# A change to a kernel

A Trainium2 kernel in Tile. Each change is traced through the code before it is run; then its result is given, and at the end why.

## The inputs

From the reference program:

~~~python
D_MODEL = 1024
BATCH = 1
SEQ = 256
DEPTH = 1
HEAD_DIM = 128
MOBA_HEADS = 6
MOBA_BLOCK = 256
MOBA_TOPK = 3
MOBA_QCHUNK = 32
GMLP_GROUPS = 6
GMLP_GROUP_DIM = 128
GMLP_CHUNK = 128
XATTN_HEADS = 4
MEM_LEN = 256
ROPE_THETA = 500000.0
ROT_DIM = HEAD_DIM // 4
EPS = 1e-6
A_WIDTH = MOBA_HEADS * HEAD_DIM
B_WIDTH = GMLP_GROUPS * GMLP_GROUP_DIM
C_WIDTH = XATTN_HEADS * HEAD_DIM
IN_SPLITS = (A_WIDTH, A_WIDTH, A_WIDTH, A_WIDTH, B_WIDTH, B_WIDTH, B_WIDTH, C_WIDTH, C_WIDTH, D_MODEL, D_MODEL, D_MODEL)
IN_WIDTH = 4 * A_WIDTH + 3 * B_WIDTH + 2 * C_WIDTH + 3 * D_MODEL
kernel_name = "hybrid_moba_gmlp_xattn_gated_layer"
_drawn_inputs = setup_inputs
def setup_inputs(seed: int = 0) -> dict:
    key = jax.random.key(seed)
    ks = jax.random.split(key, 16)
    f32 = jnp.float32
    def nrm(k, shape, fan_in):
        return jax.random.normal(k, shape, f32) * (fan_in ** -0.5)
    def gain(k, shape):
        return 1.0 + 0.1 * jax.random.normal(k, shape, f32)
    return {
        "x": jax.random.normal(ks[0], (BATCH, SEQ, D_MODEL), f32),
        "mem": jax.random.normal(ks[1], (BATCH, MEM_LEN, D_MODEL), f32),
        "norm_g": gain(ks[2], (DEPTH, D_MODEL)),
        "mem_norm_g": gain(ks[3], (DEPTH, D_MODEL)),
        "final_norm_g": gain(ks[4], (D_MODEL,)),
        "w_in": nrm(ks[5], (DEPTH, D_MODEL, IN_WIDTH), D_MODEL),
        "w_mem_kv": nrm(ks[6], (DEPTH, D_MODEL, 2 * C_WIDTH), D_MODEL),
        "gmlp_ln_g": gain(ks[7], (DEPTH, B_WIDTH)),
        "w_spatial": nrm(ks[8], (DEPTH, GMLP_GROUPS, GMLP_CHUNK, GMLP_CHUNK), GMLP_CHUNK),
        "b_spatial": gain(ks[9], (DEPTH, GMLP_GROUPS, GMLP_CHUNK)),
        "w_branch_a": nrm(ks[10], (DEPTH, A_WIDTH, D_MODEL), A_WIDTH),
        "w_branch_b": nrm(ks[11], (DEPTH, B_WIDTH, D_MODEL), B_WIDTH),
        "w_branch_c": nrm(ks[12], (DEPTH, C_WIDTH, D_MODEL), C_WIDTH),
        "w_out": nrm(ks[13], (DEPTH, D_MODEL, D_MODEL), D_MODEL),
    }
def setup_inputs(seed=0):
    import zlib
    import numpy as np
    out = dict(_drawn_inputs(seed))
    spreads = {}
    factors = {'mem_norm_g': 8.0, 'gmlp_ln_g': 2.676, 'b_spatial': 4.25}
    for name, (base, spread) in spreads.items():
        noise = np.random.default_rng([zlib.crc32(name.encode()), seed]).standard_normal(out[name].shape)
        drawn = base * np.exp(spread * noise) if base else spread * noise
        out[name] = __import__('jax').numpy.asarray(drawn.astype(out[name].dtype))
    for name, factor in factors.items():
        out[name] = (out[name] * factor).astype(out[name].dtype)
    return out
~~~

## The kernel

This version passes the check below. Parts that the changes do not touch are left out, as marked.

~~~python
from contextlib import ExitStack
import numpy as np
import concourse.bass as bass
import concourse.tile as tile
from concourse import mybir
from concourse._compat import with_exitstack
from concourse.masks import make_identity
F32 = mybir.dt.float32
F32R = mybir.dt.float32r
BF16 = mybir.dt.bfloat16
AF = mybir.ActivationFunctionType
OP = mybir.AluOpType
AX = mybir.AxisListType
PSUM = bass.MemoryType.PSUM
D = 1024
S = 256
KD = D // 128
HA, GB, HC = 6, 6, 4
AW, BW, CW = 768, 768, 512
EPS = 1e-6
SCALE = 128 ** -0.5
NEG = -3.0e38
CH = 1024
# ... lines 24 to 37 stand in the diff
PLAN = plan()
PE, DVE, ACT, POOL, QUEUE = range(5)
class Units:
    def __init__(self, start, ahead, margin):
        self.t, self.ahead, self.margin = [start] * 5, ahead, margin
        self.todo, self.end = [], {}
    def add(self, name, e, us, fn, after=(), first=False, wait=0.0, due=10 ** 6):
        self.todo.insert(0 if first else len(self.todo), (name, e, us, fn, tuple(after), wait, due))
    def chain(self, name, *parts, after=(), due=10 ** 6, first=False):
        for i, (e, us, fn) in enumerate(parts):
            n = name if i == len(parts) - 1 else f"{name}.{i}"
            self.add(n, e, us, fn, after, due=due[i] if isinstance(due, list) else due, first=first)
            after = [n]
    def run(self, e, us, ready=0.0):
        self.t[e] = max(self.t[e], ready) + us
        if e == POOL:
            self.t[DVE] += 0.4 * us
        return self.t[e]
    def ready(self, after):
        return max([self.end[a] for a in after], default=0.0) + 0.1
    def fits(self, u, i, pe, now):
        name, e, us, fn, after, wait, due = u
# ... lines 60 to 68 left out
    def slot(self, i, pe):
        now, u = self.t[PE], True
        while u:
            if pe:
                now = self.t[PE]
            u = next((u for u in self.todo if self.fits(u, i, pe, now)), None)
            if u:
                self.todo.remove(u)
                name, e, us, fn, after, wait, due = u
                at = self.ready(after)
# ... lines 79 to 85 stand in the diff
    act = ctx.enter_context(tc.tile_pool(name="act", bufs=1))
    wts = ctx.enter_context(tc.tile_pool(name="wts", bufs=1))
    work = ctx.enter_context(tc.tile_pool(name="work", bufs=2))
    psum = ctx.enter_context(tc.tile_pool(name="psum", bufs=1, space=PSUM))
    V = {}
    def slot_tile(name, shape, tag, dt=F32):
        V[name] = act.tile(shape, dt, name=name, tag=tag)
        return V[name]
    def pair(name, tag, n):
        t = slot_tile(name, [128, n, 2, S], tag, F32R)
        V[name + "h"], V[name + "l"] = t[:, :, 0, :], t[:, :, 1, :]
        return V[name + "h"], V[name + "l"]
    def bank():
        return psum.tile([128, 512], F32, name="aux", tag="aux", bufs=4)
    def acc_bank():
        return psum.tile([128, 512], F32, name="acc", tag="acc", bufs=4)
# ... lines 102 to 105 left out
    RAW, SPL, LEAD = 3, 4, 3
    raw, hi, lo = {}, {}, {}
    def raw_alloc(j):
        raw[j] = wts.tile([128, PIECE], F32, name="raw", tag="raw", bufs=RAW)
    def load_part(j, a, b):
        src = bass.AP(tensor=w.tensor, offset=w.offset + j * 128 * PIECE + a, ap=[[PIECE, 128], [1, b - a]])
        nc.sync.dma_start(raw[j][:, a:b], src)
    def load(j):
        raw_alloc(j)
        parts = 2 if 20 <= j < 31 else 1
        for i in range(parts):
            load_part(j, i * PIECE // parts, (i + 1) * PIECE // parts)
    def split_alloc(c):
        hi[c] = wts.tile([128, CH], F32R, name="hi", tag="hi", bufs=SPL)
        lo[c] = wts.tile([128, CH], F32R, name="lo", tag="lo", bufs=SPL)
# ... lines 121 to 131 left out
    def split2(src, dh, dl):
        nc.scalar.activation(dh, src, AF.Copy)
        nc.vector.tensor_tensor(dl, src, dh.bitcast(F32), OP.subtract)
    XW = S + 512
    st = [act.tile([128, NG + 4 * XW], F32, name="st0", tag="p1"), act.tile([128, 4 * XW], F32, name="st1", tag="p2")]
    gain = st[0][:, 0:NG]
    gains = const.tile([128, NG], F32, name="gains")
    def st_k(k, a, b):
        o = (NG if k < 4 else 0) + (k % 4) * XW
        return st[k // 4][:, o + a:o + b]
    def load_st(queue, k, a, b):
# ... lines 143 to 152 stand in the diff
        load_st(nc.sync, k, 0, b)
        if b < XW:
            load_st(nc.scalar, k, b, XW)
# ... lines 156 to 166 stand in the diff
    make_identity(nc, ident)
    nc.gpsimd.memset(eps, EPS)
    nc.gpsimd.tensor_copy(ones, nc.const_aps.tensor(1.0, (128, 128), F32))
    nc.scalar.preload_act_table(AF.Sqrt)
    warm = nc.const_aps.tensor(1.0, (128, 512), BF16)
# ... lines 172 to 178 stand in the diff
        return V["j" + name]
    rstd = const.tile([128, 2], F32, name="rstd")
    rstm = const.tile([128, 2], F32, name="rstm")
# ... lines 182 to 189 stand in the diff
            (DVE, 0.2, lambda: nc.vector.reciprocal(dst, rt))
    def rms_diag(r, name):
        bc["d" + name] = dg = work.tile([128, 2, 2, 128], F32R, name="dg", tag="jt", bufs=3)
        for t in range(2):
            nc.vector.tensor_scalar(dg[:, 0, t, :], ident, r[:, t:t + 1], None, op0=OP.mult)
            nc.vector.scalar_tensor_tensor(dg[:, 1, t, :], ident, r[:, t:t + 1], dg[:, 0, t, :].bitcast(F32),
                                           op0=OP.mult, op1=OP.subtract)
    def rms_bcast(name):
        bc["p" + name] = bank()
# ... lines 199 to 201 left out
    def rms_out(name):
        bc[name] = work.tile([128, S], F32, name="bc", tag="ssq", bufs=2)
        nc.scalar.activation(bc[name], bc["p" + name][:, 0:S], AF.Copy)
    def rms_all(name, r):
        return (DVE, 1.2, lambda: rms_diag(r, name)), (PE, 0.24, lambda: rms_bcast(name)), \
            (ACT, 0.4, lambda: rms_out(name))
    def gain_hi(src, g, dh):
        nc.scalar.activation(dh, src, AF.Copy, scale=g)
    def gain_lo(src, g, dh, dl):
        nc.vector.scalar_tensor_tensor(dl, src, g, dh.bitcast(F32), op0=OP.mult, op1=OP.subtract)
# ... lines 212 to 227 stand in the diff
    for name, g in PLAN:
        if name in TOK:
            chunks += [("tok", name, g * 512, 2 * i) for i in range(4)]
        else:
            chunks.append(("fea", name, g))
    n_in = len(chunks)
    for half in range(2):
        chunks += [("br", half, i) for i in range(KD)]
    n_br = len(chunks)
# ... lines 237 to 241 left out
    acc = {}
    U = Units(4.5, 2.5, 0.8)
    now = [0]
    def mm3(p, s_hi, s_lo, m_hi, m_lo, first, last):
        nc.tensor.matmul(p, s_hi, m_hi, start=first, stop=False)
        nc.tensor.matmul(p, s_hi, m_lo, start=False, stop=False)
        nc.tensor.matmul(p, s_lo, m_hi, start=False, stop=last)
    def scaled_lo(dl, p, f, dh):
        nc.vector.scalar_tensor_tensor(dl, p, f, dh.bitcast(F32), op0=OP.mult, op1=OP.subtract)
    def sub_lo(dl, p, dh):
        nc.vector.tensor_tensor(dl, p, dh.bitcast(F32), OP.subtract)
    def later(name, e, us, fn, *args, after=(), due=10 ** 6):
        U.add(name, e, us, lambda: fn(*args), after=list(after) + [f"c{now[0]}"], first=True, due=due)
# ... lines 255 to 269 stand in the diff
                                         wt[c][:, i * 512 + a:i * 512 + b], start=k + n == 0,
                                         stop=k == KD - 1 and n == len(parts) - 1)
                continue
            for t in range(2):
# ... lines 274 to 281 stand in the diff
                slot_tile(f"sigs{g}", [128, (1, 1, 3, 0, 0, 1)[g], 2, 512], ("sg0", "sg1", "p1", "", "", "p2")[g])
            sig[g] = V["sigs2"][:, g - 2] if 1 < g < 5 else V[f"sigs{g}"][:, 0]
            for t in range(2):
                nc.scalar.activation(sig[g][:, t, :], acc[name, o][t], AF.Sigmoid if g > 1 else AF.Copy)
                U.run(ACT, 0.62, U.end[f"c{c}"])
            if g < 2:
# ... lines 288 to 317 stand in the diff
        p = acc_bank()
        pa, pb = p[:, 0:S], p[:, S:2 * S]
        long = [(p, hi[c][:, hsl(k)], src[:, k].rearrange("p a s -> p (a s)")) for k in range(KD)]
        short = [(pa, lo[c][:, hsl(k)], src[:, k, 0, :]) for k in range(KD)]
        passes = long[:-1] + short + long[-1:]
        for i, (o, wt, m) in enumerate(passes):
            nc.tensor.matmul(o, wt, m, start=i == 0, stop=i == len(passes) - 1)
        def join(dst):
            nc.scalar.activation(dst, pa, AF.Copy)
            U.end[f"e{c}"] = U.run(ACT, 0.4, U.end[f"c{c}"])
            later(f"{name}{h}", DVE, 0.42, lambda: nc.vector.tensor_tensor(dst, dst, pb, OP.add), after=[f"e{c}"],
                  due=c + 1)
        if name in ("q", "k"):
            if name == "q" and h == 0:
# ... lines 332 to 354 stand in the diff
            join(V["ub"][:, h, :])
        elif name in ("ga", "gc"):
            if h == 0:
                slot_tile(name, [128, HA if name == "ga" else HC, S], name)
            join(V[name][:, h, :])
# ... lines 360 to 371 left out
    def setup_consts():
# ... lines 373 to 375 left out
        nc.gpsimd.affine_select(out=mask[:, 128:256], in_=mask[:, 128:256], pattern=[[-1, 128]], base=0,
                                channel_multiplier=1, compare_op=OP.is_ge, fill=NEG)
    def rows(a, n):
        return bass.AP(tensor=a.tensor, offset=a.offset, ap=[[0, 128], [1, n]])
    def setup_gmlp():
        nc.sync.dma_start(wsp, w_sp)
        nc.sync.dma_start(bsb.rearrange("p g t -> p (g t)"), rows(b_sp, BW))
        slot_tile("lng", [128, BW], "lng")
        nc.sync.dma_start(V["lng"], rows(ln_g, BW))
# ... lines 385 to 429 stand in the diff
            nc.sync.dma_start(*((own, part) if back else (part, own)))
    def rope_pair(r):
        x, sh = (V["mid"][:, HC - 1, i * S:i * S + S] for i in range(2))
        nc.vector.stream_shuffle(sh, x, [(i + 16) % 32 for i in range(32)])
        nc.vector.tensor_tensor(sh, sh, trig[:, 1, :], OP.mult)
        nc.vector.tensor_tensor(x, x, trig[:, 0, :], OP.mult)
        nc.vector.tensor_tensor(x, x, sh, OP.add)
    def turn_rows(dst, src, a):
        for b in range(4):
            nc.vector.transpose(dst(slice(32 * b, 32 * b + 32), slice(32 * a, 32 * a + 32)),
                                src(slice(32 * a, 32 * a + 32), slice(32 * b, 32 * b + 32)))
    TURN = (2, 3)
    def transpose4(p, blocks):
        for j, src in enumerate(blocks):
            nc.tensor.transpose(p[:, hsl(j)], src, ident)
    ST = {}
    def softmax_max(mx):
        nm = work.tile([128, 2], F32, name="nm", tag="nm", bufs=4)
        nc.vector.tensor_scalar(nm, mx, -SCALE, None, op0=OP.mult)
        return nm
    def softmax_exp(kind, h):
        nm, srcs = ST[kind + "m", h]
        sm = work.tile([128, 2], F32, name="sm", tag="sm", bufs=4)
        p = work.tile([128, 512], F32, name="p", tag="p", bufs=3)
        off = [0, srcs[0].shape[-1], srcs[0].shape[-1] + srcs[1].shape[-1]]
        for t in range(2):
            nc.scalar.activation(p[:, off[t]:off[t + 1]], srcs[t], AF.Exp, bias=nm[:, t:t + 1], scale=SCALE,
                                 accum_out=sm[:, t:t + 1])
        ST[kind, h] = (p, sm, off)
    def softmax_sum(kind, h):
        ST[kind + "r", h] = work.tile([128, 2], F32, name="rc", tag="rc", bufs=3)
        nc.vector.reciprocal(ST[kind + "r", h], ST[kind, h][1])
    def softmax_norm(kind, h):
        p, _, off = ST[kind, h]
        for t in range(2):
            pt = p[:, off[t]:off[t + 1]]
            nc.scalar.activation(pt, pt, AF.Copy, scale=ST[kind + "r", h][:, t:t + 1])
    def a_split_hi(h):
        qk = V["qk"][:, h].rearrange("p a s -> p (a s)")[:, 128:512]
        qh, ql = (work.tile([128, 384], F32R, name=n, tag=n, bufs=2) for n in ("qh", "ql"))
        nc.scalar.activation(qh, qk, AF.Copy)
        ST["q", h] = (qk, qh, ql)
    def a_split_lo(h):
        qk, qh, ql = ST["q", h]
        sub_lo(ql, qk, qh)
    def a_scores(h):
        q = V["qk"][:, h]
        _, qh, ql = ST["q", h]
        ST["as", h] = ps = bank()
        nc.tensor.matmul(ps[:, 0:128], q[:, 0, 0:128], q[:, 1, 0:128], start=True, stop=True)
        mm3(ps[:, 128:384], qh[:, 0:128], ql[:, 0:128], qh[:, 128:384], ql[:, 128:384], True, True)
    def a_max(h):
        ps = ST["as", h]
        sc = work.tile([128, 384], F32, name="sc", tag="sc", bufs=2)
        mx = work.tile([128, 2], F32, name="mx", tag="mx", bufs=3)
        for t, (a, b) in enumerate(((0, 128), (128, 384))):
            m = mask[:, 128:256] if t == 0 else mask
            nc.vector.tensor_tensor_reduce(sc[:, a:b], ps[:, a:b], m, 1.0, NEG, OP.add, OP.max,
                                           mx[:, t:t + 1])
        ST["am", h] = (softmax_max(mx), (sc[:, 0:128], sc[:, 128:384]))
# ... lines 490 to 493 left out
    def p_lo(kind, h, n):
        ps, pth, ptl = ST[kind + "T", h]
        sub_lo(ptl[:, 0:n], ps[:, 0:n], pth[:, 0:n])
    def a_pT(h):
        p = ST["a", h][0]
        ST["ap", h] = bank()
        transpose4(ST["ap", h], [p[:, hsl(j)] for j in range(3)])
    def a_turn(h, a):
        p = ST["a", h][0][:, 0:384].rearrange("p (m s) -> p m s", m=3)
        ST["ap", h] = V["mid"][:, TURN.index(h), :]
        pt = ST["ap", h][:, 0:384].rearrange("p (m s) -> p m s", m=3)
        turn_rows(lambda r, s: pt[r, :, s], lambda r, s: p[r, :, s], a)
    def a_pT_out(h):
        ps = ST["ap", h]
        pth = p_tiles("a", h, ps)
        nc.scalar.activation(pth[:, 0:S], ps[:, 0:S], AF.Copy)
        if h in TURN:
            ST["a1", h] = ps[:, S:S + 128]
            return
        ST["a1", h] = work.tile([128, 128], F32, name="pt1", tag="pt1", bufs=2)
        nc.scalar.activation(ST["a1", h], ps[:, S:S + 128], AF.Copy)
    def a_pv(h):
        _, pth, ptl = ST["aT", h]
        v0 = V["v0"]
        ST["ao", h] = ps = bank()
        mm3(ps[:, 0:S], v0[:, 0, hsl(h)], v0[:, 1, hsl(h)], pth[:, 0:S], ptl[:, 0:S], True, False)
        nc.tensor.matmul(ps[:, 128:256], V["v1"][:, hsl(h)], ST["a1", h], start=False, stop=True)
    def a_out(h):
# ... lines 522 to 528 stand in the diff
    def ln_stats():
        for t in range(2):
            st = work.tile([128, 2, 6], F32, name="bst", tag="bst")
            for i in range(2):
                nc.vector.bn_stats(st[:, i, :], V["vb"][:, t, 384 * i:384 * (i + 1)])
            nc.vector.bn_aggr(lst[:, t, :], st)
    U.chain("lnr", (DVE, 2.4, ln_stats),
            (ACT, 0.3, lambda: nc.scalar.activation(lrt, lst[:, :, 1], AF.Sqrt, bias=eps, scale=1.0)),
# ... lines 537 to 572 stand in the diff
    def ln_gain(t):
        nc.gpsimd.tensor_tensor(V["vb"][:, t, :], V["vb"][:, t, :], V["lng"], OP.mult)
    def c_scores(h):
        cx = V["cx"]
        ST["cs", h] = ps = bank()
        for t in range(2):
            mm3(ps[:, t * S:(t + 1) * S], cx[:, 0, h, tsl(t)], V["qcl"][:, h, tsl(t)], cx[:, 1, h, :],
                V["mkl"][:, h, :], True, True)
    def c_max(h):
        ps = ST["cs", h]
        mx = work.tile([128, 2], F32, name="mx", tag="mx", bufs=3)
        nc.vector.tensor_reduce(mx, ps.rearrange("p (t k) -> p t k", t=2), axis=AX.X, op=OP.max)
        ST["cm", h] = (softmax_max(mx), (ps[:, 0:256], ps[:, 256:512]))
    def c_pT(h):
        p = ST["c", h][0]
# ... lines 588 to 599 stand in the diff
    def c_pv(h):
        _, pth, ptl = ST["cT", h]
        mv = V["cx"][:, 2].rearrange("p (t a) b -> p t (a b)", t=2)
        ST["co", h] = ps = bank()
        for m in range(2):
            ms = slice(m * S, (m + 1) * S)
# ... lines 606 to 623 stand in the diff
              after=["exps"] + [f"{name}{i}" for i in range(n)])
    U.add("silu", None, 0, lambda: None, after=["gcs", "gas"] + [f"gbs{i}" for i in range(GB // 2)])
    for t in range(2):
        U.chain(f"lna{t}", (DVE, 1.1, lambda t=t: ln_centre(t)), (POOL, 2.0, lambda t=t: ln_gain(t)), after=["lnr", "gmlp", f"qsl{HA - 1}"])
    def mix_unit(i):
        ST["mp", i] = p = bank()
# ... lines 630 to 633 left out
                nc.tensor.matmul(pv[:, a, t, :], V["vb"][:, t, hsl(g)], wsp[:, g, :],
                                 start=True, stop=True)
# ... lines 636 to 643 left out
    def two_split(name, views, after, due=10 ** 6):
        def hi_part():
            src, dh, _ = views()
            nc.scalar.activation(dh, src, AF.Copy)
        def lo_part():
            src, dh, dl = views()
            nc.vector.tensor_tensor(dl, src, dh.bitcast(F32), OP.subtract)
        U.chain(name, (ACT, 0.6, hi_part), (DVE, 0.68, lo_part), after=after, due=due)
    def alloc(*specs):
        def fn():
            for s in specs:
# ... lines 655 to 661 stand in the diff
              after=[f"av{2 * i}", f"av{2 * i + 1}", "gas"])
        two_split(f"oaT{i}", lambda hs=hs: (V["qk"][:, hs, 0, :], V["ah"][:, hs, :], V["al"][:, hs, :]),
                  [f"ga_{i}", "oaTa"], due=sig2 - 2)
    U.add("ocTa", None, 0, alloc(("och", [128, HC, S], "och", F32R), ("ocl", [128, HC, S], "ocl", F32R)),
          after=[f"cs{h}" for h in range(HC)])
    for i in range(3):
        U.chain(f"mix{i}", (PE, 0.82, lambda i=i: mix_unit(i)), (DVE, 0.85, lambda i=i: mix_bias(i)),
                after=["lna0", "lna1", f"cp{HC - 1}"])
    for i in range(3):
        U.add(f"mg{i}", POOL, 1.6, lambda i=i: nc.gpsimd.tensor_tensor(
# ... lines 672 to 677 left out
    for i in range(3):
        hs = slice(2 * i, 2 * i + 2)
        two_split(f"obT{i}", lambda hs=hs: (V["ub"][:, hs, :], V["obh"][:, hs, :], V["obl"][:, hs, :]),
                  [f"mg{i}", "obTa"])
    for i in range(2):
        hs = slice(2 * i, 2 * i + 2)
# ... lines 684 to 687 left out
    U.add("fin", None, 0, load_fin, after=["oaT0", "oaT1", "oaT2"], wait=8.0)
    BR = [("a", k) for k in range(HA)] + [("b", k) for k in range(GB)] + [("c", k) for k in range(HC)]
    def y_units(half, i, after):
        k = slice(4 * half + 2 * i, 4 * half + 2 * i + 2)
        def turn():
# ... lines 693 to 697 left out
    def mm_br(c):
# ... lines 699 to 702 left out
        src = {"a": (V["ah"], V["al"], HA, 0), "b": (V["obh"], V["obl"], GB, 2),
               "c": (V["och"], V["ocl"], HC, 4)}
        for i in range(2):
            br, k = BR[2 * part + i]
            sh, sl, n, gi = src[br]
# ... lines 708 to 759 left out
    def out_store(t, n):
# ... lines 761 to 769 left out
        nc.scalar.activation(z[:, 512:768], z[:, 512:768], AF.Copy, scale=rf)
        nc.vector.scalar_tensor_tensor(z[:, 768:D], last, rf, V["fing"][:, 768:D], op0=OP.mult, op1=OP.mult)
        nc.sync.dma_start(out[:, t, 512:D], z[:, 512:D])
    for c in range(n_br + 4):
        now[0] = c
        if c == n_br:
            residual_parts()
        if c == n_br - 8:
            load_x()
        s = c + LEAD
# ... lines 780 to 786 stand in the diff
        U.end[f"c{c}"] = U.run(PE, 2.78 if kind == "fea" else 2.73, U.end.get(f"s{c}", 0.0))
        if kind == "tok":
            mm_tok(c)
        elif kind == "fea":
            mm_fea(c)
        elif kind == "br":
            mm_br(c)
        else:
            mm_out(c, 0)
            for a, b in (((0, 256), (256, 512)) if chunks[c][1] else ((0, 512),)):
                mm_out(c, 1, a, b)
        U.slot(c, True)
    assert not U.todo, [u[0] for u in U.todo]
# ... lines 800 to 823 left out
def kernel(x, mem, norm_g, mem_norm_g, final_norm_g, w_in, w_mem_kv, gmlp_ln_g, w_spatial, b_spatial,
# ... lines 825 to 827 left out
    def tr(a):
        return a[0].T.reshape(KD, 128, S).transpose(1, 0, 2)
    x, mem = np.asarray(x), np.asarray(mem)
# ... lines 831 to 833 left out
    for nm, n in (("qa", AW), ("ka", AW), ("va", AW), ("ga", AW), ("ub", BW), ("vb", BW), ("gb", BW),
                  ("qc", CW), ("gc", CW), ("ma", D), ("mb", D), ("mc", D)):
# ... lines 836 to 839 left out
    def fea(ms):
# ... lines 841 to 849 left out
    parts, two = [], []
    for name, g in PLAN:
        if name in TOK:
            parts.append(tok(cols[name][:, g * 512:(g + 1) * 512]))
        else:
            two.append(cols[name][:, g * 128:(g + 1) * 128])
            if len(two) == 2:
                parts.append(fea(two))
                two = []
    w = np.concatenate(parts + [br.reshape(-1), wo.reshape(-1)])
# ... lines 860 to 875 stand in the diff
        "w": w,
        "w_sp": np.ascontiguousarray(np.asarray(w_spatial)[0].transpose(2, 0, 1)),
        "b_sp": np.ascontiguousarray(np.asarray(b_spatial)[0]),
        "rope": np.ascontiguousarray(rope),
# ... lines 880 to 882 left out
    for nm, a in arrays.items():
        feed[f"in_{nm}_dram"] = a
        args.append(nc.dram_tensor(f"in_{nm}_dram", a.shape, mybir.dt.from_np(a.dtype), kind="ExternalInput").ap())
    args.append(nc.dram_tensor("out_0_dram", (128, 2, D), F32, kind="ExternalOutput").ap())
# ... lines 887 to 891 left out
~~~

## The check

Each version is built for the chip and then run in the instruction-level simulator with its race detector on. The run must end, and the outputs must be finite and agree with the reference within bounds. A version can fail by a data race, a semaphore race, a deadlock, NaN or inf, wrong values, a read of memory that it has not written, or a refusal by the build. The simulator fills memory that was never written with NaN and refuses most reads of bytes that still belong to an earlier tile. Tile gives a tile its slot at its first write; tiles of one tag take their slots in the order in which the code first writes them, while other ready work may be reordered; a deadlock over slots is found when the kernel is built.

## Change 1, to the kernel above

~~~diff
--- before.py
+++ after.py
@@ -24,14 +24,13 @@
 PIECE = 2 * CH
 NG = 2 * KD
 def plan():
-    p = [("vvb", g) for g in range(3)]
+    p = [("mv", 0)] + [("mk", h) for h in range(HC)] + [("vvb", g) for g in range(3)]
+    p += [("qc", h) for h in range(HC)]
     for r in range(3):
         p += [(n, h) for h in (2 * r, 2 * r + 1) for n in ("q", "k")]
-        p += ([("sig", 0)], [("gc", h) for h in range(HC)], [("ga", h) for h in range(4)])[r]
+        p += ([("sig", 0)], [("gc", h) for h in range(HC)], [("sig", 1)])[r]
         p += [("ub", 2 * r + i) for i in range(2)]
-    p += [(n, h) for n in ("qc", "mk") for h in range(HC)]
-    p += [("mv", 0), ("sig", 1)]
-    p += [("ga", h) for h in range(4, HA)]
+    p += [("ga", h) for h in range(HA)]
     p += [("gb", g) for g in range(GB)]
     return p + [("sig", g) for g in range(2, 6)]
 TOK = ("vvb", "mv", "sig")
@@ -79,7 +78,7 @@
                 self.end[name] = (at if e is None else self.run(e, us, at)) + wait
                 fn()
 @with_exitstack
-def tile_hybrid_layer(ctx: ExitStack, tc: tile.TileContext, xw, memT, mem, x, fin_g, ln_g, w, w_sp, b_sp, rope, out):
+def tile_hybrid_layer(ctx: ExitStack, tc: tile.TileContext, mw, xT, mem, x, fin_g, ln_g, w, w_sp, b_sp, rope, out):
     nc = tc.nc
     ctx.enter_context(tc.manual_schedule())
     const = ctx.enter_context(tc.tile_pool(name="const", bufs=1))
@@ -143,10 +142,10 @@
         o = 0 if k < 4 else -NG - 4 * XW
         row, at = (NG + XW, 0) if k == 0 else (XW, 128 * (NG + k * XW))
         a, b = (a and a + NG, b + NG) if k == 0 else (a, b)
-        src = bass.AP(tensor=xw.tensor, offset=xw.offset + at + a, ap=[[row, 128], [1, b - a]])
+        src = bass.AP(tensor=mw.tensor, offset=mw.offset + at + a, ap=[[row, 128], [1, b - a]])
         o += NG + k * XW if k else 0
         queue.dma_start(st[k // 4][:, o + a:o + b], src)
-    def x_k(k):
+    def mem_k(k):
         return st_k(k, 0, S)
     for k in range(KD):
         b = S + (256 if k == 0 else 128) if k < 2 else XW
@@ -156,11 +155,17 @@
     raw_alloc(2)
     load_part(2, 0, CH)
     load_part(2, CH, PIECE)
-    load(3)
     def load_x():
         slot_tile("xk", [128, 2, D], "xr")
         nc.sync.dma_start(V["xk"], x)
     load_x()
+    slot_tile("xt", [128, KD, S], "mr")
+    for i in range(2):
+        nc.sync.dma_start(V["xt"][:, 4 * i:4 * i + 4, :], xT[:, 4 * i:4 * i + 4, :])
+    load(3)
+    for t, g in enumerate(("och", "ocl")):
+        slot_tile(f"mm{t}", [128, D], g)
+        nc.sync.dma_start(V[f"mm{t}"], mem[:, t, :])
     ones = const.tile([128, 128], F32R, name="ones")
     eps = const.tile([128, 1], F32, name="eps")
     ident = const.tile([128, 128], F32, name="ident")
@@ -172,7 +177,7 @@
     wp = bank()
     for n in 8 * [512]:
         nc.tensor.matmul(wp[:, 0:n], warm[:, 0:128], warm[:, 0:n], start=True, stop=True)
-    hh, hl = pair("h", "x2", KD)
+    mh, ml = pair("m", "x2", KD)
     def join_pair(name, h):
         if h % 2 == 0:
             V["j" + name] = work.tile([128, 2, S], F32, name="jt", tag="jt", bufs=3)
@@ -182,8 +187,8 @@
     ssx = const.tile([128, 2], F32, name="ssx")
     ssm = const.tile([128, 2], F32, name="ssm")
     bc = {}
-    def row_squares(src, acc, junk):
-        nc.scalar.activation(junk, src, AF.Square, accum_out=acc)
+    def row_squares(src, acc):
+        nc.scalar.activation(src, src, AF.Square, accum_out=acc)
     rts = const.tile([128, 4], F32, name="rts")
     def rms_rows(acc, dst, rt):
         return (ACT, 0.35, lambda: nc.scalar.activation(rt, acc, AF.Sqrt, bias=eps, scale=1.0 / D)), \
@@ -212,16 +217,16 @@
     for c in range(4):
         split_alloc(c)
     for k in range(KD):
-        c, a, g = k // 2, (k % 2) * 512, gain[:, k:k + 1]
+        c, a, g = k // 2, (k % 2) * 512, gain[:, KD + k:KD + k + 1]
         if k in (0, 2):
-            nc.vector.tensor_scalar(hh[:, k, :], x_k(k), g, None, op0=OP.mult)
+            nc.vector.tensor_scalar(mh[:, k, :], mem_k(k), g, None, op0=OP.mult)
         elif k < 4:
-            gain_hi(x_k(k), g, hh[:, k, :])
+            gain_hi(mem_k(k), g, mh[:, k, :])
         for o, e in (((0, 256), (256, 512)) if k == 0 else ((0, 512),)):
             nc.scalar.activation(hi[c][:, a + o:a + e], st_k(k, S + o, S + e), AF.Copy)
         if k >= 4:
-            gain_hi(x_k(k), g, hh[:, k, :])
-        gain_lo(x_k(k), g, hh[:, k, :], hl[:, k, :])
+            gain_hi(mem_k(k), g, mh[:, k, :])
+        gain_lo(mem_k(k), g, mh[:, k, :], ml[:, k, :])
         nc.vector.tensor_tensor(lo[c][:, a:a + 512], st_k(k, S, XW), hi[c][:, a:a + 512].bitcast(F32), OP.subtract)
     nc.vector.tensor_copy(gains, gain)
     chunks = []
@@ -255,15 +260,14 @@
     sig = {}
     def mm_tok(c):
         _, name, o, k0 = chunks[c]
-        sh, sl = {"mv": ("mh", "ml"), "sig": ("nh", "nl")}.get(name, (None, None))
-        sh, sl = (V[sh], V[sl]) if sh else (hh, hl)
+        sh, sl = (mh, ml) if name == "mv" else (V["nh"], V["nl"])
         if k0 == 0:
-            acc[name, o] = [bank(), bank()] if o == 1024 else [acc_bank(), acc_bank()]
+            acc[name, o] = [acc_bank(), acc_bank()]
         for i in range(2):
             k = k0 + i
             if c < 4:
-                parts = (((hh, hi, 0, 256), (hh, hi, 256, 512)) if k == 0 else ((hh, hi, 0, 512),)) \
-                    + ((hl, hi, 0, 512), (hh, lo, 0, 512))
+                parts = (((mh, hi, 0, 256), (mh, hi, 256, 512)) if k == 0 else ((mh, hi, 0, 512),)) \
+                    + ((ml, hi, 0, 512), (mh, lo, 0, 512))
                 for n, (src, wt, a, b) in enumerate(parts):
                     for t in range(2):
                         nc.tensor.matmul(acc[name, o][t][:, a:b], src[:, k, tsl(t)],
@@ -274,8 +278,7 @@
                 mm3(acc[name, o][t], sh[:, k, tsl(t)], sl[:, k, tsl(t)], hi[c][:, i * 512:(i + 1) * 512],
                     lo[c][:, i * 512:(i + 1) * 512], k == 0, k == KD - 1)
         if k0 + 2 == KD and name == "vvb":
-            U.add(f"vvb.{o}", ACT, 1.6, lambda: evict_v(o), after=[f"vvb.{o - 512}" if o else "xrow", f"c{c}"],
-                  first=True)
+            evict_v(c, o)
         elif k0 + 2 == KD and name == "sig":
             g = o // 512
             if g != 3 and g != 4:
@@ -288,30 +291,35 @@
                 U.add(f"sgm{g}", ACT, 1.1, lambda: nc.scalar.activation(sig[g], sig[g], AF.Sigmoid),
                       after=["silu", f"c{n_in - 12 + 3 * g}"])
         elif k0 + 2 == KD:
-            slot_tile("mvl", [128, 2, CW], "mr0", F32R)
-            for t in range(2):
-                p, f = acc[name, o][t], rstm[:, t:t + 1]
-                h, l = V["cx"][:, 2, 2 * t:2 * t + 2, :].rearrange("p a b -> p (a b)"), V["mvl"][:, t, :]
-                nc.scalar.activation(h, p, AF.Copy, scale=f)
-                U.run(ACT, 0.62, U.end[f"c{c}"])
-                later(f"mvl{t}", DVE, 0.7, scaled_lo, l, p, f, h, due=c + 2)
-            U.end[f"{name}.{o}"] = U.end[f"c{c}"]
-    def evict_v(o):
+            U.add("mve", ACT, 1.25, evict_mv, after=["mrow", f"c{c}"], first=True)
+    def cross_tile():
+        if "cx" not in V:
+            slot_tile("cx", [128, 3, HC, S], "p2", F32R)
+    def evict_mv():
+        cross_tile()
+        slot_tile("mvl", [128, 2, CW], "ga", F32R)
+        for t in range(2):
+            p, f = acc["mv", 0][t], rstm[:, t:t + 1]
+            h, l = V["cx"][:, 2, 2 * t:2 * t + 2, :].rearrange("p a b -> p (a b)"), V["mvl"][:, t, :]
+            nc.scalar.activation(h, p, AF.Copy, scale=f)
+            later(f"mvl{t}", DVE, 0.7, scaled_lo, l, p, f, h, due=now[0] + 2)
+    def evict_v(c, o):
         if o == 0:
             slot_tile("v0", [128, 2, AW], "v0", F32R)
             slot_tile("v1", [128, AW], "v1")
             slot_tile("vb", [128, 2, BW], "vb")
         for t in range(2):
-            p, f = acc["vvb", o][t], rstd[:, t:t + 1]
+            p = acc["vvb", o][t]
             n = max(0, min(512, AW - o))
             if n and t == 0:
                 h, l = V["v0"][:, 0, o:o + n], V["v0"][:, 1, o:o + n]
-                nc.scalar.activation(h, p[:, 0:n], AF.Copy, scale=f)
-                later(f"v0l{o}", DVE, 0.65, scaled_lo, l, p[:, 0:n], f, h, due=now[0] + 2)
+                nc.scalar.activation(h, p[:, 0:n], AF.Copy)
+                later(f"v0l{o}", DVE, 0.65, sub_lo, l, p[:, 0:n], h, due=now[0] + 2)
             elif n:
-                nc.scalar.activation(V["v1"][:, o:o + n], p[:, 0:n], AF.Copy, scale=f)
+                nc.scalar.activation(V["v1"][:, o:o + n], p[:, 0:n], AF.Copy)
             if n < 512:
-                nc.scalar.activation(V["vb"][:, t, o + n - AW:o + 512 - AW], p[:, n:512], AF.Copy, scale=f)
+                nc.scalar.activation(V["vb"][:, t, o + n - AW:o + 512 - AW], p[:, n:512], AF.Copy)
+            U.end[f"vvb.{o}"] = U.run(ACT, 0.75, U.end[f"c{c}"])
     def mm_fea(c):
         _, name, h = chunks[c]
         src = V["m" if name == "mk" else "n"]
@@ -332,23 +340,23 @@
                 slot_tile("qk", [128, HA, 2, S], "p1")
             join(V["qk"][:, h, int(name == "k"), :])
         elif name in ("qc", "mk"):
-            if name == "qc" and h == 0:
-                slot_tile("cx", [128, 3, HC, S], "p2", F32R)
-                slot_tile("qcl", [128, HC, S], "och", F32R)
-            if name == "mk" and h == 0:
-                slot_tile("mkl", [128, HC, S], "ocl", F32R)
+            i, hs = int(name == "mk"), slice(h - 1, h + 1)
+            lows, tag = (("qcl", "och"), ("mkl", "ocl"))[i]
             tmp = join_pair(name, h)
             join(tmp[:, h % 2, :])
-            i, hs = int(name == "mk"), slice(h - 1, h + 1)
             if h % 2:
-                dh, dl = V["cx"][:, i, hs, :], V[("qcl", "mkl")[i]][:, hs, :]
+                def high():
+                    cross_tile()
+                    if lows not in V:
+                        slot_tile(lows, [128, HC, S], tag, F32R)
+                    nc.scalar.activation(V["cx"][:, i, hs, :], tmp, AF.Copy)
                 if i:
-                    f = bc["m"][:, None, :].to_broadcast([128, 2, S])
-                    U.add(f"mkf{h}", DVE, 0.7, lambda: nc.vector.tensor_tensor(tmp, tmp, f, OP.mult),
-                          after=[f"mk{h - 1}", f"mk{h}"], first=True)
-                U.chain(f"{name}l{h}", (ACT, 0.62, lambda: nc.scalar.activation(dh, tmp, AF.Copy)),
-                        (DVE, 0.7, lambda: sub_lo(dl, tmp, dh)), after=[f"mkf{h}"] if i else [f"qc{h - 1}", f"qc{h}"],
-                        first=True)
+                    U.add(f"mkf{h}", DVE, 0.7, lambda: nc.vector.tensor_tensor(
+                        tmp, tmp, bc["m"][:, None, :].to_broadcast([128, 2, S]), OP.mult),
+                        after=[f"mk{h - 1}", f"mk{h}", "mrms"], first=True)
+                U.chain(f"{name}l{h}", (ACT, 0.62, high),
+                        (DVE, 0.7, lambda: sub_lo(V[lows][:, hs, :], tmp, V["cx"][:, i, hs, :])),
+                        after=[f"mkf{h}"] if i else [f"qc{h - 1}", f"qc{h}"], first=True)
         elif name == "ub":
             if h == 0:
                 slot_tile("ub", [128, GB, S], "ub")
@@ -385,45 +393,40 @@
         for g in range(GB):
             nc.gpsimd.affine_select(out=wsp[:, g, :], in_=wsp[:, g, :], pattern=[[1, 128]], base=0,
                                     channel_multiplier=-1, compare_op=OP.is_ge, fill=0.0)
-    U.end["load_x"] = 18.5
-    U.add("nxa", None, 0, lambda: pair("n", "n2", KD))
+    U.end["load_x"], U.end["load_xt"], U.end["load_mem"] = 16.5, 19.0, 24.0
     for t in range(2):
-        U.add(f"xsq{t}", ACT, 1.25, lambda t=t: row_squares(V["xk"][:, t, :], ssx[:, t:t + 1], act.tile(
-            [128, D], F32, name="jx", tag=("och", "ocl")[t])), after=["load_x"], due=5)
-    U.chain("xrow", *rms_rows(ssx, rstd, rts[:, 0:2]), after=["xsq0", "xsq1"], due=5)
-    U.chain("xrms", *rms_all("x", rstd), after=["xrow"], due=[5, 6, 7])
-    for k in range(KD):
-        U.add(f"nm{k}", POOL, 1.05, lambda k=k: nc.gpsimd.tensor_tensor(x_k(k), x_k(k), bc["x"], OP.mult),
-              after=["xrms"], due=7)
-    for k in range(KD):
-        U.add(f"nxh{k}", ACT, 0.42, lambda k=k: gain_hi(x_k(k), gain[:, k:k + 1], V["nh"][:, k, :]),
-              after=[f"nm{k}", "nxa"], due=8 + k // 2)
-        U.add(f"nxl{k}", DVE, 0.5, lambda k=k: gain_lo(x_k(k), gain[:, k:k + 1], V["nh"][:, k, :], V["nl"][:, k, :]),
-              after=[f"nxh{k}"], due=8 + k // 2)
-    U.add("consts", POOL, 1.3, setup_consts, after=[f"nm{KD - 1}"], wait=4.0)
-    def load_mem():
-        for i in range(2):
-            slot_tile(f"mt{i}", [128, KD // 2, S], f"mr{i}")
-            nc.sync.dma_start(V[f"mt{i}"], memT[:, 4 * i:4 * i + 4, :])
-        for t, g in enumerate(("och", "ocl")):
-            slot_tile(f"mm{t}", [128, D], g)
-            nc.sync.dma_start(V[f"mm{t}"], mem[:, t, :])
-    def mem_alloc():
-        pair("m", "x2", KD)
-    def mem_k(k):
-        return V[f"mt{k // 4}"][:, k % 4, :]
-    U.add("load_mem", None, 0, load_mem, after=["xrms"], wait=12.0)
+        U.add(f"xsq{t}", ACT, 1.25, lambda t=t: row_squares(V["xk"][:, t, :], ssx[:, t:t + 1]),
+              after=["load_x"], due=3)
+    U.chain("xrow", *rms_rows(ssx, rstd, rts[:, 0:2]), after=["xsq0", "xsq1"], due=3)
+    U.chain("xrms", *rms_all("x", rstd)[:2], after=["xrow"], due=[3, 4])
+    def norm_k(k):
+        z = V["xt"][:, k, :]
+        nc.vector.scalar_tensor_tensor(z, z, gains[:, k:k + 1], bc["px"][:, 0:S], op0=OP.mult, op1=OP.mult)
+    def norm_hi(i):
+        if i == 0:
+            pair("n", "n2", KD)
+        nc.scalar.activation(V["nh"][:, 2 * i:2 * i + 2, :], V["xt"][:, 2 * i:2 * i + 2, :], AF.Copy)
+    def norm_lo(i):
+        ks = slice(2 * i, 2 * i + 2)
+        sub_lo(V["nl"][:, ks, :], V["xt"][:, ks, :], V["nh"][:, ks, :])
+    for i in range(KD // 2):
+        U.chain(f"nx{i}", (DVE, 0.4, lambda i=i: norm_k(2 * i)), (DVE, 0.4, lambda i=i: norm_k(2 * i + 1)),
+                (ACT, 0.62, lambda i=i: norm_hi(i)), (DVE, 0.7, lambda i=i: norm_lo(i)),
+                after=["xrms", "load_xt"], due=[5 + i // 2, 5 + i // 2, 6 + i // 2, 6 + i // 2])
     for t in range(2):
-        U.add(f"msq{t}", ACT, 1.25, lambda t=t: row_squares(V[f"mm{t}"], ssm[:, t:t + 1], V[f"mm{t}"]),
+        U.add(f"msq{t}", ACT, 1.25, lambda t=t: row_squares(V[f"mm{t}"], ssm[:, t:t + 1]),
               after=["load_mem"])
     U.chain("mrow", *rms_rows(ssm, rstm, rts[:, 2:4]), after=["msq0", "msq1"])
-    U.add("gmlp", POOL, 1.6, setup_gmlp, after=["msq0"], wait=8.0)
+    U.add("consts", POOL, 1.3, setup_consts, after=["nx3"], wait=4.0)
+    U.add("gmlp", POOL, 1.6, setup_gmlp, after=["vvb.0"], wait=8.0)
     def load_fin():
         slot_tile("fing", [128, D], "ga")
         nc.sync.dma_start(V["fing"], rows(fin_g, D))
+    def mid_tile():
+        if "mid" not in V:
+            slot_tile("mid", [128, HC, 512], "xr")
     def rope_move(r, back):
-        if r == 0 and not back:
-            slot_tile("mid", [128, HC, 512], "xr")
+        mid_tile()
         rows = V["mid"][:, HC - 1, 0:S]
         for i in range(4):
             part, own = rows[32 * i:32 * i + 32, :], V["qk"][0:32, 2 * r + i // 2, i % 2, :]
@@ -522,7 +525,7 @@
         nc.scalar.activation(V["qk"][:, h, 0, :], ST["ao", h][:, 0:S], AF.Copy)
     def back(stage, n):
         n -= 3 if stage == "p" else 2
-        return [] if n < 0 else [f"a{stage}{n}" if n < HA else f"c{stage}{n - HA}"]
+        return [] if n < 0 else [f"c{stage}{n}" if n < HC else f"a{stage}{n - HC}"]
     lst = const.tile([128, 2, 2], F32, name="lst")
     lrs = const.tile([128, 2], F32, name="lrs")
     lrt = const.tile([128, 2], F32, name="lrt")
@@ -537,36 +540,6 @@
             (DVE, 0.2, lambda: nc.vector.reciprocal(lrs, lrt)), after=["vvb.1024"])
     U.add("sqrts", None, 0, lambda: None, after=["lnr", "mrow"])
     U.chain("mrms", *rms_all("m", rstm), after=["mrow"])
-    mk0 = chunks.index(("fea", "mk", 0))
-    def mem_units():
-        U.add("mxa", None, 0, mem_alloc, after=["vvb.1024"])
-        for k in range(KD):
-            g = gains[:, KD + k:KD + k + 1]
-            U.add(f"mxh{k}", ACT, 0.42, lambda k=k, g=g: gain_hi(mem_k(k), g, V["mh"][:, k, :]),
-                  after=["load_mem", "mxa"], due=mk0 - 5 + k // 2)
-            U.add(f"mxl{k}", DVE, 0.5, lambda k=k, g=g: gain_lo(mem_k(k), g, V["mh"][:, k, :], V["ml"][:, k, :]),
-                  after=[f"mxh{k}"], due=mk0 - 5 + k // 2)
-    for h in range(HA):
-        if h == 2:
-            mem_units()
-        if h % 2 == 0:
-            r = h // 2
-            U.add(f"rin{r}", QUEUE, 1.6, lambda r=r: rope_move(r, False), wait=1.2,
-                  after=[f"{n}{i}" for i in (h, h + 1) for n in "qk"] + ["consts"] + ([f"rout{r - 1}"] if r else []))
-            U.add(f"rp{r}", DVE, 1.65, lambda r=r: rope_pair(r), after=[f"rin{r}"])
-            U.add(f"rout{r}", QUEUE, 1.6, lambda r=r: rope_move(r, True), after=[f"rp{r}"], wait=1.2)
-        U.chain(f"qsl{h}", (ACT, 0.5, lambda h=h: a_split_hi(h)), (DVE, 0.55, lambda h=h: a_split_lo(h)),
-                after=[f"rout{h // 2}"] + ([f"as{h - 2}.0"] if h > 1 else []))
-        U.chain(f"as{h}", (PE, 0.55, lambda h=h: a_scores(h)), (DVE, 0.9, lambda h=h: a_max(h)),
-                (ACT, 1.0, lambda h=h: softmax_exp("a", h)), after=[f"qsl{h}", "sqrts"] + back("p", h))
-        U.chain(f"an{h}", (DVE, 0.2, lambda h=h: softmax_sum("a", h)), (ACT, 0.75, lambda h=h: softmax_norm("a", h)),
-                after=[f"as{h}"])
-        turn = [(DVE, 1.1, lambda h=h, a=a: a_turn(h, a)) for a in range(4)] if h in TURN else \
-            [(PE, 0.33, lambda h=h: a_pT(h))]
-        U.chain(f"ap{h}", *turn, (ACT, 0.42 if h in TURN else 0.72, lambda h=h: a_pT_out(h)),
-                after=[f"an{h}"] + back("v", h))
-        U.chain(f"av{h}", (DVE, 0.42, lambda h=h: p_lo("a", h, S)), (PE, 0.55, lambda h=h: a_pv(h)),
-                (ACT, 0.4, lambda h=h: a_out(h)), after=[f"ap{h}"])
     def ln_centre(t):
         vb = V["vb"][:, t, :]
         nc.vector.tensor_scalar(vb, vb, lst[:, t, 0:1], lrs[:, t:t + 1], op0=OP.subtract, op1=OP.mult)
@@ -588,12 +561,11 @@
         ST["cp", h] = bank()
         transpose4(ST["cp", h], [p[:, hsl(j)] for j in (0, 2, 1, 3)])
     def c_turn(h, a):
-        if h == 0 and a == 0:
-            V["ct"] = V["mid"]
+        mid_tile()
         p = ST["c", h][0].rearrange("p (t m s) -> p m t s", t=2, m=2)
-        pt = V["ct"][:, h, :].rearrange("p (m t s) -> p m t s", t=2, m=2)
+        pt = V["mid"][:, h, :].rearrange("p (m t s) -> p m t s", t=2, m=2)
         turn_rows(lambda r, s: pt[r, :, :, s], lambda r, s: p[r, :, :, s], a)
-        ST["cp", h] = V["ct"][:, h, :]
+        ST["cp", h] = V["mid"][:, h, :]
     def c_pT_out(h):
         ps = ST["cp", h]
         nc.scalar.activation(p_tiles("c", h, ps), ps, AF.Copy)
@@ -606,18 +578,37 @@
             mm3(ps[:, 0:S], mv[:, m, hsl(h)], V["mvl"][:, m, hsl(h)], pth[:, ms], ptl[:, ms], m == 0, m == 1)
     def c_out(h):
         if "oc" not in V:
-            slot_tile("oc", [128, HC, S], "mr1")
+            slot_tile("oc", [128, HC, S], "mr")
         nc.scalar.activation(V["oc"][:, h, :], ST["co", h][:, 0:S], AF.Copy)
     for h in range(HC):
         U.chain(f"cs{h}", (PE, 0.72, lambda h=h: c_scores(h)), (DVE, 0.9, lambda h=h: c_max(h)),
                 (ACT, 1.15, lambda h=h: softmax_exp("c", h)),
-                after=[f"qcl{h | 1}", f"mkl{h | 1}", "sqrts"] + back("p", HA + h), due=n_in - 26 + h)
+                after=[f"qcl{h | 1}", f"mkl{h | 1}", "sqrts"] + back("p", h))
         U.chain(f"cn{h}", (DVE, 0.2, lambda h=h: softmax_sum("c", h)), (ACT, 0.85, lambda h=h: softmax_norm("c", h)),
                 after=[f"cs{h}"])
         turn = [(DVE, 1.25, lambda h=h, a=a: c_turn(h, a)) for a in range(4)] if h < 3 else             [(PE, 0.44, lambda h=h: c_pT(h))]
-        U.chain(f"cp{h}", *turn, (ACT, 0.62, lambda h=h: c_pT_out(h)), after=[f"cn{h}"] + back("v", HA + h))
+        U.chain(f"cp{h}", *turn, (ACT, 0.62, lambda h=h: c_pT_out(h)), after=[f"cn{h}"] + back("v", h))
         U.chain(f"cv{h}", (DVE, 0.68, lambda h=h: p_lo("c", h, 512)), (PE, 0.72, lambda h=h: c_pv(h)),
                 (ACT, 0.4, lambda h=h: c_out(h)), after=[f"cp{h}", "mvl0", "mvl1"])
+    for h in range(HA):
+        if h % 2 == 0:
+            r = h // 2
+            U.add(f"rin{r}", QUEUE, 1.6, lambda r=r: rope_move(r, False), wait=1.2,
+                  after=[f"{n}{i}" for i in (h, h + 1) for n in "qk"] + ["consts"] + ([f"rout{r - 1}"] if r else []))
+            U.add(f"rp{r}", DVE, 1.65, lambda r=r: rope_pair(r), after=[f"rin{r}"])
+            U.add(f"rout{r}", QUEUE, 1.6, lambda r=r: rope_move(r, True), after=[f"rp{r}"], wait=1.2)
+        U.chain(f"qsl{h}", (ACT, 0.5, lambda h=h: a_split_hi(h)), (DVE, 0.55, lambda h=h: a_split_lo(h)),
+                after=[f"rout{h // 2}"] + ([f"as{h - 2}.0"] if h > 1 else []))
+        U.chain(f"as{h}", (PE, 0.55, lambda h=h: a_scores(h)), (DVE, 0.9, lambda h=h: a_max(h)),
+                (ACT, 1.0, lambda h=h: softmax_exp("a", h)), after=[f"qsl{h}", "sqrts"] + back("p", HC + h))
+        U.chain(f"an{h}", (DVE, 0.2, lambda h=h: softmax_sum("a", h)), (ACT, 0.75, lambda h=h: softmax_norm("a", h)),
+                after=[f"as{h}"])
+        turn = [(DVE, 1.1, lambda h=h, a=a: a_turn(h, a)) for a in range(4)] if h in TURN else \
+            [(PE, 0.33, lambda h=h: a_pT(h))]
+        U.chain(f"ap{h}", *turn, (ACT, 0.42 if h in TURN else 0.72, lambda h=h: a_pT_out(h)),
+                after=[f"an{h}"] + back("v", HC + h))
+        U.chain(f"av{h}", (DVE, 0.42, lambda h=h: p_lo("a", h, S)), (PE, 0.55, lambda h=h: a_pv(h)),
+                (ACT, 0.4, lambda h=h: a_out(h)), after=[f"ap{h}"])
     U.add("exps", None, 0, lambda: None, after=[f"as{h}" for h in range(HA)] + [f"cs{h}" for h in range(HC)])
     for name, n in (("gc", HC), ("ga", HA)):
         U.add(name + "s", ACT, n * 0.25, lambda name=name: nc.scalar.activation(V[name], V[name], AF.Silu),
@@ -655,7 +646,7 @@
                 slot_tile(*s)
         return fn
     sig2 = chunks.index(("tok", "sig", 1024, 6))
-    U.add("oaTa", None, 0, lambda: pair("a", "x2", HA), after=["mv.0"])
+    U.add("oaTa", None, 0, lambda: pair("a", "x2", HA), after=["c7"])
     for i in range(3):
         hs = slice(2 * i, 2 * i + 2)
         U.add(f"ga_{i}", POOL, 1.6, lambda hs=hs: gate_unit(V["qk"][:, hs, 0, :], V["ga"][:, hs, :]),
@@ -780,7 +771,8 @@
         U.slot(c, False)
         if s > 3:
             split(s)
-            U.end[f"s{s}"] = U.run(DVE, 1.23, U.run(ACT, 1.05, max(U.end.get(f"c{s - SPL}", 0), 9.0 + 1.45 * s)))
+            came = {2: 14.0, 3: 20.5, 4: 25.5, 5: 28.0}.get(s // 2, 0.0)
+            U.end[f"s{s}"] = U.run(DVE, 1.23, U.run(ACT, 1.05, max(U.end.get(f"c{s - SPL}", 0), came)))
         if s % 2 == 1 and 3 < s // 2 + 2 < n_pieces:
             load(s // 2 + 2)
         kind = chunks[c][0]
@@ -860,16 +852,16 @@
     gains = np.concatenate([np.asarray(norm_g)[0].reshape(KD, 128).T, np.asarray(mem_norm_g)[0].reshape(KD, 128).T],
                            axis=1)
     first = w[:2 * 128 * PIECE].reshape(2, 128, 4, 512).transpose(1, 0, 2, 3).reshape(128, KD, 512)
-    xw = np.concatenate([tr(x), first], axis=2)
-    xw = [np.concatenate([gains, xw[:, 0]], axis=1)] + [xw[:, k] for k in range(1, KD)]
+    mw = np.concatenate([tr(mem), first], axis=2)
+    mw = [np.concatenate([gains, mw[:, 0]], axis=1)] + [mw[:, k] for k in range(1, KD)]
     pos = np.arange(S, dtype=np.float32)
     inv = (np.float32(500000.0) ** (-np.arange(0, 32, 2, dtype=np.float32) / np.float32(32))).astype(np.float32)
     ang = inv[:, None] * pos[None, :]
     cs, sn = np.cos(ang).astype(np.float32), np.sin(ang).astype(np.float32)
     rope = np.tile(np.stack([np.concatenate([cs, cs]), np.concatenate([-sn, sn])], axis=1), (4, 1, 1))
     arrays = {
-        "xw": np.concatenate([a.reshape(-1) for a in xw]),
-        "memT": np.ascontiguousarray(tr(mem)),
+        "mw": np.concatenate([a.reshape(-1) for a in mw]),
+        "xT": np.ascontiguousarray(tr(x)),
         "mem": np.ascontiguousarray(mem[0].reshape(2, 128, D).transpose(1, 0, 2)),
         "x": np.ascontiguousarray(x[0].reshape(2, 128, D).transpose(1, 0, 2)),
         "fin_g": np.ascontiguousarray(final_norm_g), "ln_g": np.ascontiguousarray(np.asarray(gmlp_ln_g)[0]),
~~~

### Trace

1. The diff, hunk by hunk.
   - `plan()`: mv is now chunks 0-3, mk 4-7, vvb 8-19, qc 20-23; then q/k groups, sig0, gc, sig1 and ub; all ga, then gb, then sig2-5.
   - Signature and `feed`: `xw, memT` become `mw, xT`.
   - Prologue: st0/st1 (tags p1, p2) carry mem and the mv weights. `xt` takes tag mr. mm0/mm1 (och, ocl) are loaded early, and `load(3)` moves later.
   - `pair("m","x2")` replaces h. `row_squares` works in place. The prologue gain is `KD + k`.
   - `mm_tok`, `evict_mv`, `evict_v`: acc banks only. mvl moves to tag ga, and cx is created on demand.
   - mk/qc join: `high()` creates qcl/mkl late.
   - x norm units `nx*`, with `bc["px"]` read from PSUM; the `mxh` units are dropped.
   - `back` and the c/a order are swapped. `mid_tile` is on demand, and oc takes tag mr.
   - `oaTa` comes after c7; `came` replaces the load-time model.

2. Does the host packing follow the plan? mv is one group of 512 columns, so it fills four chunks, which are two pieces. `first = w[:2 * 128 * PIECE]` is therefore exactly mv. Between token groups the feature counts are 4 (mk), 4+4 (qc, q/k), 2+4+4+2+4, then 2+6+6. All are even, so `two` is empty at each token group. `arrays` gives mw, xT, mem, x in the order of the signature. `tr(x)` is (128, KD, S), the shape of `V["xt"]`. Closed.

3. Is the algebra kept? `mh` is mem times `gain[:, KD + k]`, without the row factor. mv takes `rstm[:, t:t + 1]` in `evict_mv`, and mk takes `bc["m"]` in `mkf`. x is scaled in `norm_k` by `gains[:, k]` and `bc["px"]`, so `evict_v` drops `scale=f`, and `sub_lo(l, p, h)` is the matching low part. sig, q, qc and vvb all read the normalised `n`. `bc["m"]` is now looked up inside the lambda, after "mrms", so the name exists by then. Closed.

4. Is `norm_k` legal? z and the `[P,1]` gain are in SBUF and `bc["px"]` is the only PSUM input; the Trainium skill permits at most one PSUM tensor input. All start at partition 0, and the output is a 4-byte tile in SBUF. `gains` is written by `tensor_copy(gains, gain)` in the prologue. The lines of `rms_bcast` are left out, but `rms_out` reads the same `[:, 0:S]`, so those columns are its result.

5. Does `V["nh"]` exist at chunk 8? xsq and xrow have due 3, xrms [3, 4], and nx2/nx3 [6, 6, 7, 7]. The body of `fits` is left out; the older units relied on due in the same manner (xrms [5, 6, 7], nx 8 + k // 2). `pair("n","n2")` runs in `norm_hi(0)`, and nx0 stands ahead of nx1 to nx3 in `todo` with equal or earlier dues. Its first matmul reader is chunk 8, after slot 7. Closed as far as the lines print.

6. Does squaring in place destroy x or mem? `xk` is next used after the reload at `c == n_br-8`; `nx` reads `xt`, not `xk`. mm0/mm1 feed only msq, while the mem used in matmuls lies in st0/st1. Closed.

7. Acc banks: four. mv takes two and holds them until `mve`, which has no due, and the DVE reads mvl0/mvl1 that it queues. mk0 to mk3 take one each. mk0's bank is freed by `join` and the DVE add with `due=c + 1`, so mk0 and mk1 hold the other two, mk2 takes mk0's and mk3 takes mk1's from the free pool. vvb at chunk 8 needs two, and the mk adds are due by then. Even a late `mve` leaves two banks circulating. Its inputs need `load_mem` at 24.0, two squares of 1.25 on ACT, then a root and a reciprocal; model time passes 24 around chunk 5, so it should be emitted near chunks 5-7. If slots were assigned by strict rotation, mk2 would need mv's bank, and an ACT `join` for mk2 ahead of `mve` would close a cycle. Slots come from a free pool, so this is only a residual risk.

8. Tag jt, 3 slots: dg of x, tmp of mk0/1, tmp of mk2/3, dg of m. The mk tmps are held until mkf, which waits on "mrms", which needs the fourth tile. dg of x is last read by the PE broadcast (due 4), so its slot is free for dg of m. No cycle. The next user is qc0 at chunk 20, well after mrow.

9. Tags och, ocl: mm0, then qcl, then och; mm1, then mkl, then ocl. mkl is made in `high()`, behind mkf and "mrms", hence after both msq. qcl is made after chunk 21. The final pair comes after all cs. Tag x2: m is last read at chunk 7, and `oaTa` waits on c7. Tag p2: st1, cx, sigs5. cx is first written after the prologue readers of st1, whichever caller of `cross_tile` comes first.

10. Tag ga: mvl, ga, fing. ga is first written by the join at chunk 54. mvl is last read by `c_pv(3)`. If all of cv3 were emitted after that join, ACT would wait on a PE instruction that waits on DVE work behind ga0's add, which waits on the join: a deadlock. The four heads, at about 9 us of chained work each and overlapped, have some 28 chunks of 2.75 us, or 77 us. They also stand ahead of the a units in `todo`. Likely emitted in time.

11. Tag p1: st0, qk, sigs2. qk must be read out by oaT before the eviction at chunk 69. q5 and k5 are now chunks 46-47. Rope takes about 7 us, then two heads, gas after ga at chunk 59, ga_ and oaT with due 67. The a chain ends near chunks 55-57, and gas near 60. That leaves several chunks, tighter than before but positive.

12. `mid`: c_turn writes rows 0-2, rope row 3, and a_turn rows 0 and 1 for heads 2 and 3. Could a_turn(2) precede a read of ct row 0? ap2 needs `back("v", 6)`, which is av0; ap0 needs cv2; cp2 needs cv0. So cv0 is emitted before ap2. For row 1: ap3 needs av1, ap1 needs cv3, cp3 needs cv1. Closed. mid takes slot xr after xsq; `load_x` comes much later.

13. oc on tag mr comes after xt, whose last read is nx3's low part by chunk 7. Closed. Space: xt is 8 KiB in mr, replacing mr0 plus mr1 at 4 + 4 KiB. mvl (4 KiB) fits ga's 6 KiB. No growth shows in the printed tags.

14. Removed names: "mv.0" is replaced by c7 in oaTa. "vvb.0" and "vvb.1024" are still set, by `U.end[f"vvb.{o}"]`, and serve gmlp and lnr. mvl0/mvl1 come from `later`. "mrms" and "xrow" remain. `consts` now waits on nx3, which exists. No printed dangling wait is left.

15. Weighing: no certain fault appears. The riskiest new access is the first write of ga over mvl at chunk 54. It is held off by the c chain standing ahead of the a chain in `todo`, with inputs ready from about chunk 25. Next are the acc banks around `mve`, and qk before sigs2. Each would show as a deadlock at build. The forecast is a pass, with deadlock the main alternative.

Verdict before the run: it passes the check (chance of passing: 72 in 100).

### Result

The version passed the check.

## Why change 1 passed

A near version deadlocked:

~~~text
DeadlockException: Deadlock detected!
Tile mid_923 (needed by I-924, InstDMACopy from kernel.py::431) is waiting for a slot of tag 'xr' of pool 'act' (bufs=1); all of that tag's slots are held by ct_914.
If the tiles on a line above must be live at the same time, raise bufs= for their tag or give some of them another tag.
  line 878, in kernel: with tile.TileContext(nc) as tc:
~~~

From that version to this one:

~~~diff
--- before.py
+++ after.py
@@ -423,7 +423,9 @@
         slot_tile("fing", [128, D], "ga")
         nc.sync.dma_start(V["fing"], rows(fin_g, D))
+    def mid_tile():
+        if "mid" not in V:
+            slot_tile("mid", [128, HC, 512], "xr")
     def rope_move(r, back):
-        if r == 0 and not back:
-            slot_tile("mid", [128, HC, 512], "xr")
+        mid_tile()
         rows = V["mid"][:, HC - 1, 0:S]
         for i in range(4):
@@ -560,10 +562,9 @@
         transpose4(ST["cp", h], [p[:, hsl(j)] for j in (0, 2, 1, 3)])
     def c_turn(h, a):
-        if h == 0 and a == 0:
-            slot_tile("ct", [128, HC, 512], "xr")
+        mid_tile()
         p = ST["c", h][0].rearrange("p (t m s) -> p m t s", t=2, m=2)
-        pt = V["ct"][:, h, :].rearrange("p (m t s) -> p m t s", t=2, m=2)
+        pt = V["mid"][:, h, :].rearrange("p (m t s) -> p m t s", t=2, m=2)
         turn_rows(lambda r, s: pt[r, :, :, s], lambda r, s: p[r, :, :, s], a)
-        ST["cp", h] = V["ct"][:, h, :]
+        ST["cp", h] = V["mid"][:, h, :]
     def c_pT_out(h):
         ps = ST["cp", h]
~~~

Weakest place: tag `xr`, one slot. Rope rows and the cross-attention turns both need scratch there while the two chains interleave.

In the near version, `c_turn` wrote its own `ct` and `rope_move` wrote `mid`, both on `xr`. The message says `mid_923`, needed by a DMA copy, waits for the slot that `ct_914` holds. `ct` stays live until the last accesses by the heads it serves (`h < 3`). Likely the blocked copy stands on the sync queue ahead of weight loads, which the chunks emitted before those accesses need. The message does not print that cycle.

This version has one tile: `mid_tile()` creates it only under `if "mid" not in V`, whichever chain comes first, so no second claim on `xr` arises between rope and the turns. Contents stay apart: `c_turn` uses rows 0-2, rope uses row `HC - 1` = 3, and `a_turn` reuses rows 0 and 1. For row 0, ap2 needs av0, av0 needs ap0, ap0 needs cv2 and so cp2, which needs cv0; for row 1, ap3 leads back through av1, ap1 and cv3 to cp3, which needs cv1.

The deciding rule, that a tile needs a free slot of its tag, comes from the message and the code (`bufs=1`).

On a chip. No chip run of this version is shown, and a pass in the simulator leaves that open.

The trace in hindsight. The forecast was right. Step 12 comes nearest to the deciding tile: it closed the row overlaps of `mid` correctly. It did not ask what a second `xr` tile would do, and step 15 ranked `ga` as riskiest instead.

False: step 10, "at about 9 us of chained work each". The printed costs sum to 11.24 for heads 0-2 and 6.68 for head 3; 77 us still covers them. Step 8 stops short at "held until mkf": `tmp` is read after mkf by `high` and by the `sub_lo` that follows, which does not change its conclusion.

Steps 5 and 7 rested on the left-out body of `fits` and on modelled times. The pass settles for the checker the open doubts on the acc banks, on `ga` over mvl, and on qk before sigs2; the passing version has none of these as a fault.

To carry over. When two interleaved unit chains take scratch from a tag with `bufs=1`, check whether they share one tile with disjoint or ordered rows; a second tile must wait until the first has been released, after its last access.
